# A change to a kernel

A Trainium2 kernel in raw Bass. Each change is traced through the code before it is run; then its result is given, and at the end why.

## The inputs

From the reference program:

~~~python
D_MODEL = 1024
BATCH = 1
SEQ = 256
DEPTH = 1
DEC_BATCH = 8
DEC_SEQ = 4
PAST_LEN = 2048
PAGE_SIZE = 128
ML_H = 4
ML_DK = 128
ML_DV = 128
ML_W = ML_H * ML_DV
MLSTM_CHUNK = 64
GD_H = 4
GD_DK = 128
GD_DV = 128
GD_W = GD_H * GD_DV
GD_CONV_CH = 2 * GD_H * GD_DK + GD_W
CONV_W = 4
GDN_CHUNK = 64
XA_H = 4
XA_DH = 128
XA_W = XA_H * XA_DH
MEM_LEN = 256
N_GROUPS = 4
EXPERTS_PER_GROUP = 4
N_EXPERTS = N_GROUPS * EXPERTS_PER_GROUP
TOP_K_IN_GROUP = 2
D_EXPERT = 512
EPS = 1e-6
IN_SIZES = (ML_H * ML_DK, ML_H * ML_DK, ML_W, ML_H, ML_H, ML_W,
            GD_CONV_CH, GD_H, GD_H, GD_W,
            XA_W,
            D_MODEL, D_MODEL, D_MODEL)
N_IN = sum(IN_SIZES)
kernel_name = 'hybrid_mlstm_gdn_memxattn_hmoe_step'
~~~

The reference program's inputs, by name, type and shape:

~~~text
x_prompt: float32 [1, 256, 1024]
x_sample: float32 [8, 4, 1024]
mem_prompt: float32 [1, 256, 1024]
cache_mem_k: float32 [1, 8, 256, 4, 128]
cache_mem_v: float32 [1, 8, 256, 4, 128]
state_mlstm_C: float32 [1, 8, 4, 128, 128]
state_mlstm_n: float32 [1, 8, 4, 128]
state_mlstm_m: float32 [1, 8, 4]
state_gdn_S: float32 [1, 8, 4, 128, 128]
state_gdn_conv: float32 [1, 8, 3, 1536]
norm_mix: float32 [1, 1024]
w_in: float32 [1, 1024, 7696]
b_igate: float32 [1, 4]
b_fgate: float32 [1, 4]
mlstm_norm: float32 [1, 512]
conv_w: float32 [1, 4, 1536]
a_log: float32 [1, 4]
dt_bias: float32 [1, 4]
gdn_norm: float32 [1, 128]
mem_norm: float32 [1, 1024]
w_mem_kv: float32 [1, 1024, 1024]
w_br_mlstm: float32 [1, 512, 1024]
w_br_gdn: float32 [1, 512, 1024]
w_br_xattn: float32 [1, 512, 1024]
w_out: float32 [1, 1024, 1024]
norm_ffn: float32 [1, 1024]
w_router_group: float32 [1, 1024, 4]
b_router_group: float32 [1, 4]
w_router_expert: float32 [1, 1024, 16]
b_router_expert: float32 [1, 16]
w_exp_gate: float32 [1, 16, 1024, 512]
w_exp_up: float32 [1, 16, 1024, 512]
w_exp_down: float32 [1, 16, 512, 1024]
final_norm: float32 [1024]
~~~

## The kernel

This version passes the check below. Parts that the changes do not touch are left out, as marked.

~~~python
from contextlib import ExitStack
import numpy as np
import concourse.bass as bass
from concourse import mybir
F32 = mybir.dt.float32
I32 = mybir.dt.int32
ALU = mybir.AluOpType
ACT = mybir.ActivationFunctionType
AX = mybir.AxisListType
D = 1024
KD = D // 128
SEQ, NB, DS = 256, 8, 4
NS = NB * DS
T = SEQ + NS
TILES = [(0, 128), (128, 128), (SEQ, NS)]
H, DH = 4, 128
W = H * DH
# ... lines 18 to 25 left out
G, EG = 4, 4
E = G * EG
SLOTS = 64
EPS = 1e-6
NEG = -1e30
RING, UNIT = 6, 4096
RING0 = 4
NSCRAP = 40
ARENA, SMALL = 19056, 1620
QSCALE = DH ** -0.5
PASSES = -(-T // SLOTS)
# ... lines 37 to 45 left out
C_ID, C_NEGP, C_NEGS, C_LVL = 0, 128, 256, 288
C_SEL = C_LVL + LEVELS * 128
C_BROW = C_SEL + H * 128
C_BCOL = C_BROW + NB * NS
C_IOTA = C_BCOL + NB
C_TRI = C_IOTA + SLOTS
# ... lines 52 to 58 stand in the diff
    t[:, C_ID:C_ID + 128] = s == l
    t[:, C_NEGP:C_NEGP + 128] = np.where((s // L == l // L) & (s <= l), 0, NEG)
    t[:NS, C_NEGS:C_NEGS + NS] = np.where((s // DS == l // DS) & (s <= l), 0, NEG)[:NS, :NS]
# ... lines 62 to 75 left out
def bc(ap, *shape):
    return ap.to_broadcast(list(shape))
def build(nc, a, out):
    ctx = ExitStack()
    def sb(name, *shape):
        return ctx.enter_context(nc.sbuf_tensor(name, list(shape), F32))
    def sem(name):
        return ctx.enter_context(nc.semaphore(name))
    ring = sb("ring", 128, RING, UNIT)
    cst = sb("cst", 128, C_N)
    ones = sb("ones", 128, 128)
    hT = sb("hT", 128, KD, T)
    brT = [sb(f"brT{j}", 128, H, T) for j in range(3)]
    small = sb("small", 128, SMALL)
    arena = sb("arena", 128, ARENA)
    flag = ctx.enter_context(nc.sbuf_tensor("flag", [1, 1], I32))
    PS = ctx.enter_context(nc.psum_tensor("PS", [128, 8, 512], F32))
    ident = cst[:, C_ID:C_ID + 128]
    at = [0]
    def tiny(*shape):
        n = int(np.prod(shape[1:]))
        v = small[0:shape[0], at[0]:at[0] + n]
        at[0] += n
        assert at[0] <= SMALL
        if len(shape) == 3:
            v = v.rearrange("p (a b) -> p a b", b=shape[2])
        if len(shape) == 4:
            v = v.rearrange("p (a b c) -> p a b c", b=shape[2], c=shape[3])
        return v
    def place(start, *shape):
        n = int(np.prod(shape[1:]))
        assert start + n <= ARENA, (start, shape)
        v = arena[0:shape[0], start:start + n]
        if len(shape) == 3:
            v = v.rearrange("p (a b) -> p a b", b=shape[2])
        if len(shape) == 4:
            v = v.rearrange("p (a b c) -> p a b c", b=shape[2], c=shape[3])
        return v, start + n
# ... lines 114 to 120 left out
    gffn = tiny(128, KD)
# ... lines 122 to 126 left out
    cols = tiny(128, 3, 8, H)
    hs4 = tiny(128, 12, H)
    nst = tiny(128, NB * H + H)
    rst = tiny(128, 3)
    negmax = tiny(128, H)
    psumx = tiny(128, H)
# ... lines 133 to 139 stand in the diff
        return full[b], n + 1
    def bank_of(name):
        return PS[:, uses[name][0], :]
    def freed(name):
        return free[uses[name][0]]
    dve_step, act_step = sem("dve_step"), sem("act_step")
    steps = {"dve": 0, "act": 0}
    def dstep(ins):
        steps["dve"] += 1
        ins.then_inc(dve_step, 1)
        nc.vector.wait_ge(dve_step, steps["dve"])
# ... lines 151 to 155 left out
    def sg(name):
        if name not in S:
            S[name] = sem(name)
        return S[name]
# ... lines 160 to 190 left out
    gout, p = place(p, 128, 3, W)
# ... lines 192 to 206 left out
    rset, _ = place(p - 640, H, T)
# ... lines 208 to 260 left out
    Ss[1], q = spare(q, 128, NB, DH)
    Ss[2], q = spare(0, 128, NB, DH)
# ... lines 263 to 282 stand in the diff
    oh2 = tiny(128, 3, 4)
    rtmp = tiny(128, 3, 4)
    rt1 = tiny(128, 12, 3)
    msk = tiny(128, 3, E)
    cmb = tiny(128, 3, E)
    rkm = tiny(128, 3, E)
# ... lines 289 to 294 stand in the diff
    ROW_I, ROW_F, ROW_A, ROW_B = (R0[:, j, :] for j in range(4))
    ROW_Z, ROW_E = R1[:, 0:2, :], R1[:, 2:4, :]
# ... lines 297 to 309 left out
    units = []
# ... lines 311 to 315 left out
    for kind, j, n in (("br", 0, 0), ("gate", 0, 0), ("gate", 0, 1), ("gate", 2, 0), ("br", 2, 0), ("gate", 2, 1),
                       ("gate", 1, 0), ("gate", 1, 1), ("br", 1, 0)):
# ... lines 318 to 325 left out
    unit_no = {name: n for n, (name, _) in enumerate(units)}
    unit_last = {}
    def unit_ready(name):
        n = unit_no[name]
# ... lines 330 to 365 stand in the diff
    def gtaken(kind, j, p, g):
        b, n = g_order(kind, j, p, g)
        return free[b], n
# ... lines 369 to 377 stand in the diff
        return full[g_uses[(kind, j)][0]]
    def gfree(kind, j):
        return free[g_uses[(kind, j)][0]]
# ... lines 381 to 386 left out
    def _(pe):
        def use(name, b):
            uses[name] = (b, count[b])
            if count[b]:
                pe.wait_ge(free[b], count[b])
            count[b] += 1
            return PS[:, b, :]
# ... lines 394 to 445 left out
        for hf in range(2):
# ... lines 447 to 517 left out
        for t, (t0, n) in enumerate(TILES):
# ... lines 519 to 618 left out
        for t, (t0, n) in enumerate(TILES):
# ... lines 620 to 729 left out
        for t, (t0, n) in enumerate(TILES):
# ... lines 731 to 820 left out
            else:
# ... lines 822 to 838 left out
                for b in range(NB):
                    for h in range(H):
                        pe.matmul(o[hp[h], 0:DH], qdm[:, h, b, :], Ss[h][:, b, :], start=(b == 0), stop=False,
                                  skip_group_check=True)
                pe.wait_ge(*taken("vn2"))
                for h in range(H):
                    ins = pe.matmul(o[hp[h], 0:DH], QKT[0:n, hc[h]], vn[0:n, hv[h]], start=False, stop=True,
                                    skip_group_check=True)
# ... lines 847 to 879 left out
        for nn in range(2):
# ... lines 881 to 902 left out
        def keep_busy(n):
            for _ in range(n):
                pe.matmul(PS[:, 3, :], ident, cst[:, 0:512], start=True, stop=True)
# ... lines 906 to 908 left out
        pe.wait_ge(free[3], count[3])
        keep_busy(4)
        for t, (t0, n) in enumerate(TILES):
# ... lines 912 to 920 left out
        pe.wait_ge(sg("msk"), 1)
        pe.wait_ge(sg("ones"), 1)
        o = use("rank", 2)
        for t, (t0, n) in enumerate(TILES):
            for u in range(t + 1):
                ins = pe.matmul(o[0:n, E * t:E * t + E],
                                cst[0:n, C_TRI:C_TRI + n] if u == t else ones[:, 0:n],
                                msk[0:TILES[u][1], u, :], start=(u == 0), stop=(u == t))
# ... lines 929 to 979 stand in the diff
                    o = gbank("aT", e)
                    for c in range(2):
                        ins = pe.transpose(o[:, 128 * c:128 * c + 128], actb[:, e % 2, 128 * c:128 * c + 128], ident)
                    ins.then_inc(gfull("aT", e), 1)
# ... lines 984 to 990 stand in the diff
                    o = gbank("dn", 2 * pr_ + nn)
# ... lines 992 to 1028 stand in the diff
        def load_unit(n, name, src):
            sp.dma_start(unit(name).rearrange("p (c n) -> p c n", c=src.shape[1]), src) \
                .then_inc(ring_full[n % RING0], 16)
        sp.dma_start(ident, a["table"][:, C_ID:C_ID + 128]).then_inc(sg("id_in"), 16)
        for j in (3, 4):
            sp.dma_start(xin[:, j, :], a["mem_prompt"][0, 128 * (j - 3):128 * (j - 2), :]).then_inc(sg(f"xin{j}"), 16)
        r = 0
        for x, n in ((a["norm_mix"][0], KD), (a["mem_norm"][0], KD), (a["mlstm_norm"][0], H),
                     (a["gdn_norm"][0], 1)):
            sp.dma_start(vrow[r:r + n, :], x.rearrange("(r c) -> r c", c=128)).then_inc(sg("vrow_in"), 16)
# ... lines 1039 to 1041 left out
        for k in range(0, KD, 2):
            sp.dma_start(unit("kvK")[:, 512 * k:512 * k + 1024].rearrange("p (c n) -> p c n", c=2),
                         units[0][1][:, k:k + 2, :]).then_inc(ring_full[0] if k == 6 else sg(f"kvK{k // 2}"), 16)
        for j, (t0, n) in enumerate(TILES):
            x = a["x_prompt"][0, t0:t0 + n, :] if j < 2 else a["x_sample"].rearrange("b s d -> (b s) d")
            sp.dma_start(xin[0:n, j, :], x).then_inc(sg(f"xin{j}"), 16)
        load_unit(1, *units[1])
        sp.dma_start(cst[:, C_NEGP:C_N], a["table"][:, C_NEGP:C_N]).then_inc(sg("cst_in"), 16)
        sp.dma_start(wg[:, :, 0:8], w_in[:, O_IF:O_IF + 8].rearrange("(c p) n -> p c n", p=128)) \
# ... lines 1051 to 1098 stand in the diff
            sp.dma_start(y, x2[0:n, t, :]).then_inc(sg("y_out"), 16)
        sp.wait_ge(sg("y_out"), 48)
    @block.gpsimd
    def _(pool):
        small_in = sg("small_in")
        for dst, src in ((bias4[:, 0:1], a["b_igate"][0]), (bias4[:, 1:2], a["b_fgate"][0]),
                         (bias4[:, 2:3], a["dt_bias"][0]), (bias4[:, 3:4], a["a_log"][0])):
# ... lines 1106 to 1112 stand in the diff
        pool.dma_start(crow[0:NB * HIST, :], a["state_gdn_conv"][0].rearrange("b s c -> (b s) c")) \
            .then_inc(sg("crow_in"), 16)
        pool.dma_start(crow[NB * HIST:, :], a["conv_w"][0]).then_inc(sg("crow_in"), 16)
# ... lines 1116 to 1129 left out
        pool.wait_ge(sg("rows"), 1)
# ... lines 1131 to 1175 left out
        for h in range(H):
            pool.wait_ge(sg("Ssd"), h + 1)
            pool.dma_start(out["S_s"][0, :, h].rearrange("b k v -> k b v"), Ss[h]).then_inc(sg("Ss_out"), 16)
        pool.wait_ge(sg("Ss_out"), 16 * H)
        pool.wait_ge(sg("Sp_out"), 16)
        pool.wait_ge(*filled(("hbT", 2)))
        for t, (t0, n) in enumerate(TILES):
            x = a["x_prompt"][0, t0:t0 + n, :] if t < 2 else a["x_sample"].rearrange("b s d -> (b s) d")
# ... lines 1184 to 1189 stand in the diff
    @block.scalar
    def _(act):
        def run(o, i, f, **kw):
            return act.activation(o, i, f, **kw)
# ... lines 1194 to 1204 left out
        def copy_out(name, o, i, scale=1.0, wait=True):
            if wait:
                act.wait_ge(*filled(name))
            run(o, i, ACT.Copy, scale=scale).then_inc(freed(name), 1)
# ... lines 1209 to 1221 left out
        for hf in range(2):
# ... lines 1223 to 1229 left out
        run(ROW_E, ROW_E, ACT.Ln, bias=1.0).then_inc(sg("rowL"), 1)
        for t, (t0, n) in enumerate(TILES):
            rows_out("q", t, q_t, 1.0)
        for t, (t0, n) in enumerate(TILES):
            rows_out("k", t, k_t, QSCALE)
        act.wait_ge(sg("rowX"), 1)
        run(STK_EN, ROW_M, ACT.Exp, scale=-1.0)
# ... lines 1237 to 1241 left out
        for t, (t0, n) in enumerate(TILES):
# ... lines 1243 to 1252 left out
        for t, (t0, n) in enumerate(TILES):
# ... lines 1254 to 1303 left out
        for t, (t0, n) in enumerate(TILES):
# ... lines 1305 to 1310 left out
        for t, (t0, n) in enumerate(TILES):
# ... lines 1312 to 1364 left out
        for t, (t0, n) in enumerate(TILES):
# ... lines 1366 to 1417 left out
        for nn in range(2):
# ... lines 1419 to 1423 left out
        def rms_x2(t, n, where):
            astep(run(where[0:n, :], x2[0:n, t, :], ACT.Square, accum_out=rst[0:n, t:t + 1]))
            astep(run(rst[0:n, t:t + 1], rst[0:n, t:t + 1], ACT.Ln, scale=1.0 / D, bias=EPS))
            run(rst[0:n, t:t + 1], rst[0:n, t:t + 1], ACT.Exp, scale=-0.5).then_inc(sg("rst"), 1)
# ... lines 1428 to 1451 stand in the diff
                    act.wait_ge(sg("ea_free"), it * 4 + (e + 1))
# ... lines 1453 to 1479 stand in the diff
        cp = dve.tensor_copy
        marks = [0]
        def mark(sem_, n=1):
            marks[0] = (marks[0] + 1) % NSCRAP
            dve.memset(scrap[:, marks[0]:marks[0] + 1], 0.0).then_inc(sem_, n)
        dve.wait_ge(*filled("vec"))
        cp(vecT, bank_of("vec")[:, 0:NV]).then_inc(freed("vec"), 1)
        dve.wait_ge(*taken("vec"))
        for j in (3, 4, 0, 1, 2):
            n = NS if j == 2 else 128
            if j == 0:
                for i, (_, m) in enumerate(TILES):
                    dve.wait_ge(sg("rstd"), i + 1)
                    ts(xin[0:m, i, :], xin[0:m, i, :], rstd[0:m, i:i + 1], None, ALU.mult).then_inc(sg("x_norm"), 1)
            for hf in range(2):
                g0 = (V_MEM if j > 2 else V_MIX) + 4 * hf
                dst = memT[:, 4 * hf:4 * hf + 4, 128 * (j - 3):128 * (j - 2)] if j > 2 else \
                    hT[:, 4 * hf:4 * hf + 4, TILES[j][0]:TILES[j][0] + n]
                dve.wait_ge(*filled(("xT", j, hf)))
                tt(dst, bank_of(("xT", j, hf))[:, 0:4 * n].rearrange("p (c l) -> p c l", c=4),
                   bc(vecT[:, g0:g0 + 4].unsqueeze(2), 128, 4, n), ALU.mult).then_inc(freed(("xT", j, hf)), 1)
# ... lines 1501 to 1544 left out
        for t, (t0, n) in enumerate(TILES):
# ... lines 1546 to 1561 left out
        for t, (t0, n) in enumerate(TILES):
# ... lines 1563 to 1571 left out
        for t, (t0, n) in enumerate(TILES):
            for j, name in enumerate(("cols", "dec")):
                src = bank_of(name)[0:n, 128 * t:128 * t + 128].rearrange("p (q f) -> p q f", f=32)[:, :, 0:H]
# ... lines 1575 to 1578 left out
        for t, (t0, n) in enumerate(TILES):
# ... lines 1580 to 1604 left out
        for t, (t0, n) in enumerate(TILES):
# ... lines 1606 to 1801 left out
        for t, (t0, n) in enumerate(TILES):
# ... lines 1803 to 1933 left out
        for nn in range(2):
# ... lines 1935 to 1945 left out
        for t, (t0, n) in enumerate(TILES):
            for nn in range(2):
                name = (("out", nn), t)
                dve.wait_ge(*filled(name))
                if t < 2:
                    xx = x2[:, t, 512 * nn:512 * nn + 512]
                    ins = tt(xx, xx, bank_of(name), ALU.add)
                else:
                    for c in range(4):
                        xx = x2[0:NS, t, 512 * nn + 128 * c:512 * nn + 128 * c + 128]
# ... lines 1956 to 1961 left out
        for t, (t0, n) in enumerate(TILES):
# ... lines 1963 to 1970 left out
        for t, (t0, n) in enumerate(TILES):
# ... lines 1972 to 1974 left out
        first = cst[:, C_FIRST:C_FIRST + 3 * EG]
        flat = lambda x: x.rearrange("p t e -> p (t e)")
        w4 = lambda x: bc(x.unsqueeze(2), 128, 3, 4)
# ... lines 1978 to 1983 left out
        tt(rtmp, LG[:, :, 0:G], w4(rt1[:, 0, :]), ALU.subtract).then_inc(sg("lge"), 1)
        le = LG[:, :, G:20].rearrange("p t (g e) -> p t g e", g=G)
        lesel = rkm[:, :, 0:4]
        by_group = lambda x: x.rearrange("p t (g e) -> p t g e", g=G)
        chosen = bc(oh.unsqueeze(3), 128, 3, G, EG)
# ... lines 1989 to 1991 left out
        dstep(stt(lesel, oh1, NEG, lesel, ALU.mult, ALU.add))
        best(oh3, lesel, rt1[:, 2, :])
# ... lines 1994 to 1999 stand in the diff
        dve.wait_ge(sg("top_r"), 1)
        dstep(ts(rt1[:, 6, :], rt1[:, 5, :], 1.0, None, ALU.add))
# ... lines 2002 to 2050 stand in the diff
                    dve.wait_ge(sg("ea"), it * 4 + (e + 1))
                    stt(ee, ee, 1.0, gbank("gu", e)[:, 0:256], ALU.add, ALU.mult).then_inc(sg("silu"), 1)
                    dve.wait_ge(sg("silu"), it * 4 + (e + 1))
                    stt(ab, ee, 0.5, gbank("gu", e)[:, 256:512], ALU.mult, ALU.mult).then_inc(sg("act"), 1)
# ... lines 2055 to 2103 stand in the diff
            stt(x2[0:n, t, :], x2[0:n, t, :], rst[0:n, t:t + 1], gfin[0:n, :], ALU.mult, ALU.mult) \
                .then_inc(sg("y"), 1)
# ... lines 2106 to 2112 left out
def kernel(**inputs):
# ... lines 2114 to 2122 left out
    a["table"] = nc.dram_tensor("in_table", (128, C_ALL), F32, kind="ExternalInput").ap()
# ... lines 2124 to 2128 left out
~~~

## The check

Each version is built for the chip and then run in the instruction-level simulator with its race detector on. The run must end, and the outputs must be finite and agree with the reference within bounds. A version can fail by a data race, a semaphore race, a deadlock, NaN or inf, wrong values, a read of memory that it has not written, or a refusal by the build. The simulator fills memory that was never written with NaN and refuses most reads of bytes that still belong to an earlier tile.

## Change 1, to the kernel above

~~~diff
--- before.py
+++ after.py
@@ -52,7 +52,9 @@
 C_FIRST = C_TRI + 128
 C_N = C_FIRST + 3 * EG
 C_RST = C_N
-C_ALL = C_RST + T
+C_Z = C_RST + T
+C_ALL = C_Z + D
+NONE = 4096.0
 def constants():
     t = np.zeros((128, C_ALL), np.float32)
     s, l = np.arange(128)[:, None], np.arange(128)[None, :]
@@ -133,7 +135,7 @@
     COL_RS, COL_W, COL_IW, COL_EN, COL_G, COL_B, COL_EG, COL_KD = range(8)
     full = [sem(f"full{b}") for b in range(8)]
     free = [sem(f"free{b}") for b in range(8)]
-    ring_full = [sem(f"ring_full{s}") for s in range(RING)]
+    ring_full = [sem(f"ring_full{s}") for s in range(RING + 2)]
     uses, count = {}, [0] * 8
     def filled(name):
         b, n = uses[name]
@@ -263,20 +265,29 @@
     Ss[3], q = spare(q, 128, NB, DH)
     vnb[1], q = spare(q, NS, NB, DH)
     x2, p = place(ARENA - 3 * D, 128, 3, D)
+    sid = ctx.enter_context(nc.sbuf_tensor("sid", [128, 6], mybir.dt.uint32))
+    xrows = nc.dram_tensor("moe_in", (E * SLOTS, D), F32, kind="Internal").ap()
+    zrows = nc.dram_tensor("moe_out", (E * SLOTS, D), F32, kind="Internal").ap()
     h2p, p = place(0, 128, 3, D)
     h2T, p = place(p, 128, KD, T)
-    Pm, p = place(p, 128, 3, E * SLOTS)
-    Pw, p = place(p, 128, 3, E * SLOTS)
-    PwT, p = place(p, 128, E // 2, T)
-    hg, p = place(p, 128, KD, 4 * SLOTS)
+    PAIRS_AT = 3 * D + 4 * SLOTS * KD + D
+    hg, p = place(3 * D, 128, KD, 4 * SLOTS)
+    xg0, p = place(p, 128, D)
+    assert p <= PAIRS_AT
+    xg1, p = place(PAIRS_AT + 2 * UNIT, 128, D)
     assert p <= ARENA - 3 * D
+    xg = [xg0, xg1]
+    gat = ring[:, 0:2, :].rearrange("p a b -> p (a b)")[:, 0:6 * D].rearrange("p (t k n) -> p t k n", t=3, k=2)
     gfin = hT[:, :, :].rearrange("p a b -> p (a b)")[:, 0:D]
-    ysum = hT[:, :, :].rearrange("p a b -> p (a b)")[:, D:D + 256]
-    outp, p = place(3 * D, 128, D)
-    ea, p = place(p, 128, 2, 256)
-    actb, p = place(p, 128, 2, 256)
+    outp = [hT[:, :, :].rearrange("p a b -> p (a b)")[:, D:2 * D],
+            brT[2][:, :, :].rearrange("p a b -> p (a b)")[:, 0:D]]
+    actb = brT[0][:, :, :].rearrange("p a b -> p (a b)")[:, 512:1024].rearrange("p (a b) -> p a b", a=2)
     actT = [brT[0][:, :, :].rearrange("p a b -> p (a b)")[:, 256 * j:256 * j + 256] for j in range(2)]
-    pws = [brT[1][:, :, :].rearrange("p a b -> p (a b)")[:, T * j:T * j + T] for j in range(2)]
+    route = brT[1][:, :, :].rearrange("p a b -> p (a b)")
+    sel = route[:, 0:6 * E].rearrange("p (t k e) -> p t k e", t=3, k=2)
+    prod = route[:, 6 * E:12 * E].rearrange("p (t k e) -> p t k e", t=3, k=2)
+    slot0, rank2, past, sidf, w_in_pass = (route[:, 12 * E + 8 * j:12 * E + 8 * j + 6] for j in range(5))
+    ea = route[:, 256:768].rearrange("p (a b) -> p a b", a=2)
     LG = tiny(128, 3, 20)
     oh = tiny(128, 3, 4)
     oh1 = tiny(128, 3, 4)
@@ -289,6 +300,7 @@
     le4 = tiny(128, 3, E)
     wr = tiny(128, KD, 20)
     scrap = tiny(1, NSCRAP)
+    tick = tiny(1, 1)
     oh3 = tiny(128, 3, 4)
     le12 = tiny(128, 12)
     R0, R1, R2 = (brT[j][0:H] for j in range(3))
@@ -330,36 +342,40 @@
         return ring_full[n % RING0], 16 * (n // RING0 + 1)
     def unit(name):
         return ring[:, unit_no[name] % RING0, :]
-    GROUP = [("hg", j, 4 + j) for j in range(4)]
+    GROUP = []
     for pr_ in range(2):
         e0, e1 = 2 * pr_, 2 * pr_ + 1
+        GROUP += [("xT", 2 * pr_, (5, 7)[pr_]), ("xT", 2 * pr_ + 1, (6, 5)[pr_])]
         GROUP += [("gu", e0, 0), ("gu", e1, 1), ("aT", e0, 2), ("aT", e1, 2)]
         GROUP += [("dn", 2 * pr_, 3), ("dn", 2 * pr_ + 1, 4)]
-        GROUP += [("y", 5 * pr_ + j, 5 + (5 * pr_ + j) % 3) for j in range(5)]
     g_uses, g_count = {}, [0] * 8
     for kind, j, b in GROUP:
         g_uses[(kind, j)] = (b, g_count[b])
         g_count[b] += 1
-    SLOT_T = [3, 3, 2, 0, 0, 0, 0, 0]
     g_base = [0] * 8
-    UPG = 12
-    G_UNITS = [("g", 0), ("u", 0), ("g", 1), ("u", 1), ("d", 0), ("d", 1),
-               ("g", 2), ("u", 2), ("g", 3), ("u", 3), ("d", 2), ("d", 3)]
-    g_unit = {x: n for n, x in enumerate(G_UNITS)}
-    G_LAST = [("gu", 0), ("gu", 0), ("gu", 1), ("gu", 1), ("dn", 1), ("dn", 1),
-              ("gu", 2), ("gu", 2), ("gu", 3), ("gu", 3), ("dn", 3), ("dn", 3)]
-    G_SLOTS = [4, 5, 2, 3, 0, 1]
+    G_PAIRS = [("gu", 0), ("gu", 1), ("d", 0), ("gu", 2), ("gu", 3), ("d", 1)]
+    PAIR_SLOTS = [4, 2, 6, 0]
+    NPAIR = len(PAIR_SLOTS)
     slot_before = [max((n for n in range(NU) if n % RING0 == s_), default=-1) if s_ < RING0 else -1
-                   for s_ in range(RING)]
-    def gslot(x):
-        return G_SLOTS[g_unit[x] % RING]
-    def gready(x, p, g):
-        s_ = gslot(x)
+                   for s_ in range(8)]
+    def pair_no(kind, e, g):
+        return 6 * g + G_PAIRS.index(("gu", e) if kind in "gu" else ("d", e // 2))
+    def gslot(kind, e, g):
+        return PAIR_SLOTS[pair_no(kind, e, g) % NPAIR] + ((kind == "u") if kind in "gu" else e % 2)
+    def gunits(s_):
+        if s_ < RING:
+            return ring[:, s_:s_ + 2, :]
+        return arena[:, PAIRS_AT:PAIRS_AT + 2 * UNIT].rearrange("p (a b) -> p a b", a=2)
+    def gunit(kind, e, g):
+        s_ = gslot(kind, e, g)
+        return ring[:, s_, :] if s_ < RING else arena[:, PAIRS_AT + (s_ - RING) * UNIT:PAIRS_AT + (s_ - RING + 1) * UNIT]
+    def gready(kind, e, p, g):
+        s_ = gslot(kind, e, g)
         before = slot_before[s_] // RING0 + 1
-        return ring_full[s_], (4 * p + g) * (16 * UPG // RING) + 16 * (before + g_unit[x] // RING + 1)
+        return ring_full[s_], p * (16 * 6 * G // NPAIR) + 16 * (before + pair_no(kind, e, g) // NPAIR + 1)
     def g_order(kind, j, p, g):
         b, n = g_uses[(kind, j)]
-        return b, (4 * p + g) * g_count[b] + (p * SLOT_T[b]) + (g_base[b] + n)
+        return b, (4 * p + g) * g_count[b] + (g_base[b] + n)
     def gfilled(kind, j, p, g):
         b, n = g_order(kind, j, p, g)
         return full[b], n + 1
@@ -369,9 +385,6 @@
     def moved(kind, j, p, g):
         b, n = g_order(kind, j, p, g)
         return free[b], n + 1
-    def t_order(e, p):
-        b = e % 3
-        return b, p * (4 * g_count[b] + SLOT_T[b]) + (g_base[b] - SLOT_T[b] + e // 3)
     def gbank(kind, j):
         return PS[:, g_uses[(kind, j)][0], :]
     def gfull(kind, j):
@@ -929,51 +942,39 @@
         for u, (t0, n) in enumerate(TILES):
             ins = pe.matmul(o[0:1, 3 * E:4 * E], ones[0:n, 0:1], msk[0:n, u, :], start=(u == 0), stop=(u == 2))
         ins.then_inc(full[2], 1)
-        keep_busy(3)
-        def slots_T(p=None):
-            for e in range(E // 2):
-                if e % (EG // 2) == 0:
-                    pe.wait_ge(sg("Pm"), (0 if p is None else p * G) + (2 * e // EG + 1))
-                if p is None:
-                    o = use(("PwT", e), e % 3)
-                else:
-                    b, n = t_order(e, p)
-                    pe.wait_ge(free[b], n)
-                    o = PS[:, b, :]
-                for t, (t0, n) in enumerate(TILES):
-                    ins = pe.transpose(o[:, t0:t0 + n], Pw[0:n, t, 128 * e:128 * e + 128], ident[0:n, 0:n])
-                ins.then_inc(full[e % 3], 1)
-                if p is None and e % 2:
-                    keep_busy(1)
-        slots_T()
+        keep_busy(12)
         for b in range(8):
             g_base[b] = count[b]
+        def turn_slots(pr_, p, g):
+            pe.wait_ge(sg(f"xg{pr_}"), 16 * (4 * p + (g + 1)))
+            for hf in range(2):
+                pe.wait_ge(*gtaken("xT", 2 * pr_ + hf, p, g))
+                o = gbank("xT", 2 * pr_ + hf)
+                for c in range(4):
+                    ins = pe.transpose(o[:, 128 * c:128 * c + 128],
+                                       xg[pr_][:, 512 * hf + 128 * c:512 * hf + 128 * c + 128], ident)
+                ins.then_inc(gfull("xT", 2 * pr_ + hf), 1)
         def group(p, g):
-            for j in range(4):
-                pe.wait_ge(*gtaken("hg", j, p, g))
-                o = gbank("hg", j)
-                for c in (2 * j, 2 * j + 1):
-                    for t, (t0, n) in enumerate(TILES):
-                        ins = pe.matmul(o[:, 256 * (c % 2):256 * (c % 2) + 256], h2p[0:n, t, 128 * c:128 * c + 128],
-                                        Pm[0:n, t, bass.ds(g * 256, 256)], start=(t == 0), stop=(t == 2))
-                ins.then_inc(gfull("hg", j), 1)
+            if g == 0:
+                turn_slots(0, p, 0)
+                turn_slots(1, p, 0)
             for pr_ in range(2):
                 for e in (2 * pr_, 2 * pr_ + 1):
-                    pe.wait_ge(*gready(("g", e), p, g))
-                    pe.wait_ge(*gready(("u", e), p, g))
+                    pe.wait_ge(*gready("g", e, p, g))
+                    pe.wait_ge(*gready("u", e, p, g))
                     pe.wait_ge(*gtaken("gu", e, p, g))
                     o = gbank("gu", e)
-                    s0 = gslot(("g", e))
+                    w = gunits(gslot("g", e, g))
                     for k in range(KD):
-                        if e == 0 and k % 2 == 0:
-                            pe.wait_ge(*moved("hg", k // 2, p, g))
+                        if e % 2 == 0 and k % 4 == 0:
+                            pe.wait_ge(*moved("xT", 2 * pr_ + k // 4, p, g))
                         for hf in range(2):
                             ins = pe.matmul(o[64 * hf:64 * hf + 64, :], hg[:, k, 64 * e:64 * e + 64],
-                                            ring[:, s0:s0 + 2, 512 * k + 256 * hf:512 * k + 256 * hf + 256],
+                                            w[:, :, 512 * k + 256 * hf:512 * k + 256 * hf + 256],
                                             start=(k == 0), stop=(k == KD - 1))
                     ins.then_inc(gfull("gu", e), 1)
-                if pr_ == 1:
-                    scatter(0, p, g)
+                if g < G - 1:
+                    turn_slots(pr_, p, g + 1)
                 for e in (2 * pr_, 2 * pr_ + 1):
                     pe.wait_ge(sg("act"), (4 * p + g) * 4 + (e + 1))
                     pe.wait_ge(*gtaken("aT", e, p, g))
@@ -984,7 +985,7 @@
                 for e in (2 * pr_, 2 * pr_ + 1):
                     pe.wait_ge(*moved("aT", e, p, g))
                 for x in range(2):
-                    pe.wait_ge(*gready(("d", 2 * pr_ + x), p, g))
+                    pe.wait_ge(*gready("d", 2 * pr_ + x, p, g))
                 for nn in range(2):
                     pe.wait_ge(*gtaken("dn", 2 * pr_ + nn, p, g))
                 for nn in range(2):
@@ -992,37 +993,18 @@
                     for c in range(4):
                         hf, cc = c // 2, c % 2
                         for x in range(2):
-                            w = ring[:, gslot(("d", 2 * pr_ + x)), D * c + 512 * nn:D * c + 512 * nn + 512]
+                            w = gunit("d", 2 * pr_ + x, g)[:, D * c + 512 * nn:D * c + 512 * nn + 512]
                             ins = pe.matmul(o[64 * x:64 * x + 64, :],
                                             actT[x][:, 128 * cc + 64 * hf:128 * cc + 64 * hf + 64], w,
                                             start=(c == 0), stop=(c == 3))
                     ins.then_inc(gfull("dn", 2 * pr_ + nn), 1)
-            scatter(1, p, g)
-        def scatter(pr_, p, g):
-            pe.wait_ge(sg("pws"), (4 * p + g) * 2 + (pr_ + 1))
-            for nn in range(2):
-                pe.wait_ge(*moved("dn", 2 * pr_ + nn, p, g))
-                for t, (t0, n) in enumerate(TILES[0:2]):
-                    j = 5 * pr_ + 2 * nn + t
-                    pe.wait_ge(*gtaken("y", j, p, g))
-                    pe.matmul(gbank("y", j), pws[pr_][:, t0:t0 + n], outp[:, 512 * nn:512 * nn + 512],
-                              start=True, stop=True).then_inc(gfull("y", j), 1)
-            j = 5 * pr_ + 4
-            pe.wait_ge(*gtaken("y", j, p, g))
-            for nn in range(2):
-                for c in range(4):
-                    ins = pe.matmul(gbank("y", j)[NS * c:NS * c + NS, 128 * nn:128 * nn + 128], pws[pr_][:, SEQ:T],
-                                    outp[:, 512 * nn + 128 * c:512 * nn + 128 * c + 128], start=True, stop=True,
-                                    skip_group_check=True)
-            ins.then_inc(gfull("y", j), 1)
-        with pe.Fori(0, G) as g:
+        for g in range(G):
             group(0, g)
         pe.wait_ge(sg("flag"), 1)
         most = pe.value_load(flag[0:1, 0:1], min_val=0, max_val=T)
         with pe.If(most > SLOTS):
             with pe.Fori(1, PASSES) as p:
-                slots_T(p)
-                with pe.Fori(0, G) as g:
+                for g in range(G):
                     group(p, g)
     @block.sync
     def _(sp):
@@ -1051,48 +1033,52 @@
             .then_inc(sg("wg_in"), 16)
         sp.dma_start(wg[:, :, 8:16], w_in[:, O_GAB:O_GAB + 8].rearrange("(c p) n -> p c n", p=128)) \
             .then_inc(sg("wg_in"), 16)
+        zrow = a["table"][:, C_Z:C_Z + D].unsqueeze(1)
         for n, (name, src) in enumerate(units[2:], 2):
             if n >= RING0:
                 sp.wait_ge(*filled(unit_last[units[n - RING0][0]]))
             load_unit(n, name, src)
-        def load_group(p, g, first):
-            for u, (kind, e) in enumerate(G_UNITS):
-                if first and G_SLOTS[u % RING] >= RING0 and u < RING:
-                    if u == 0:
-                        sp.wait_ge(*filled(("hbT", 2)))
-                        sp.wait_ge(sg("Ss_out"), 16 * H)
-                elif first and u < RING:
-                    sp.wait_ge(*filled(unit_last[units[slot_before[G_SLOTS[u]]][0]]))
-                elif u < RING:
-                    kd_, j = G_LAST[u + UPG - RING]
-                    b, n = g_uses[(kd_, j)]
-                    sp.wait_ge(full[b], prev_order(kd_, j, p, g))
+            if unit_no["gout"] <= n < unit_no["gout"] + 2:
+                r = 512 * (n - unit_no["gout"])
+                sp.dma_start(xrows[r:r + 512, :].rearrange("(p c) n -> p c n", p=128), bc(zrow, 128, 4, D)) \
+                    .then_inc(sg("zeroed"), 16)
+        def last_reader(q, p):
+            g, j = divmod(q, 6)
+            kind, e = G_PAIRS[j]
+            return gfilled("gu", e, p, g) if kind == "gu" else gfilled("dn", 2 * e + 1, p, g)
+        def load_pairs(p):
+            first = isinstance(p, int)
+            for q in range(6 * G):
+                g, j = divmod(q, 6)
+                kind, e = G_PAIRS[j]
+                s_ = PAIR_SLOTS[q % NPAIR]
+                if q >= NPAIR:
+                    sp.wait_ge(*last_reader(q - NPAIR, p))
+                elif not first:
+                    sp.wait_ge(*last_reader(q - NPAIR + 6 * G, p - 1))
+                elif s_ == 4:
+                    sp.wait_ge(*filled(("hbT", 2)))
+                    sp.wait_ge(sg("Ss_out"), 16 * H)
+                elif s_ == 6:
+                    sp.wait_ge(*filled((("out", 1), 2)))
                 else:
-                    sp.wait_ge(*gfilled(*G_LAST[u - RING], p, g))
-                w = {"g": "w_exp_gate", "u": "w_exp_up", "d": "w_exp_down"}[kind]
-                if kind == "d":
-                    src = a[w][0, bass.ds(g * EG + e, 1)].rearrange("e (c p) n -> p (e c) n", p=128)
-                else:
-                    src = a[w][0, bass.ds(g * EG + e, 1)].rearrange("e (p c) n -> p (e c) n", p=128)
-                sp.dma_start(ring[:, gslot((kind, e)), :].rearrange("p (c n) -> p c n", c=4 if kind == "d" else 8),
-                             src).then_inc(ring_full[gslot((kind, e))], 16)
-        def prev_order(kind, j, p, g):
-            b, n = g_uses[(kind, j)]
-            if isinstance(g, int):
-                if g:
-                    return (4 * p + (g - 1)) * g_count[b] + p * SLOT_T[b] + (g_base[b] + n + 1)
-                return (4 * p - 1) * g_count[b] + (p - 1) * SLOT_T[b] + (g_base[b] + n + 1)
-            return (4 * p + g) * g_count[b] + p * SLOT_T[b] + (g_base[b] + n + 1 - g_count[b])
-        load_group(0, 0, True)
-        with sp.Fori(1, G) as g:
-            load_group(0, g, False)
+                    for x in (s_, s_ + 1):
+                        sp.wait_ge(*filled(unit_last[units[slot_before[x]][0]]))
+                for kd_, ex in ((("g", e), ("u", e)) if kind == "gu" else (("d", 2 * e), ("d", 2 * e + 1))):
+                    w = a[{"g": "w_exp_gate", "u": "w_exp_up", "d": "w_exp_down"}[kd_]][0, EG * g + ex]
+                    if kd_ == "d":
+                        src = w.rearrange("(c p) n -> p c n", p=128)
+                    else:
+                        src = w.rearrange("(p c) n -> p c n", p=128)
+                    sp.dma_start(gunit(kd_, ex, g).rearrange("p (c n) -> p c n", c=4 if kd_ == "d" else 8),
+                                 src).then_inc(ring_full[gslot(kd_, ex, g)], 16)
+        load_pairs(0)
         sp.wait_ge(sg("flag"), 1)
         most = sp.value_load(flag[0:1, 0:1], min_val=0, max_val=T)
         with sp.If(most > SLOTS):
             with sp.Fori(1, PASSES) as p:
-                load_group(p, 0, False)
-                with sp.Fori(1, G) as g:
-                    load_group(p, g, False)
+                sp.wait_ge(sg("added"), p)
+                load_pairs(p)
         for t, (t0, n) in enumerate(TILES):
             y = out["y_prompt"][0, t0:t0 + n, :] if t < 2 else out["y_sample"].rearrange("b s d -> (b s) d")
             sp.wait_ge(sg("y"), t + 1)
@@ -1106,7 +1092,7 @@
             pool.dma_start(dst, src.rearrange("(n a) -> n a", a=1)).then_inc(small_in, 16)
         pool.dma_start(brb[:, 0:G], a["b_router_group"][0].partition_broadcast(128)).then_inc(small_in, 16)
         pool.dma_start(brb[:, G:20], a["b_router_expert"][0].partition_broadcast(128)).then_inc(small_in, 16)
-        pool.dma_start(rset, a["table"][0:H, C_RST:C_ALL]).then_inc(small_in, 16)
+        pool.dma_start(rset, a["table"][0:H, C_RST:C_RST + T]).then_inc(small_in, 16)
         pool.dma_start(m0, a["state_mlstm_m"][0].rearrange("b h -> h b"), allow_slow_non_contiguous=True) \
             .then_inc(small_in, 16)
         pool.dma_start(gffn, a["norm_ffn"][0].rearrange("(p c) -> p c", c=KD)).then_inc(small_in, 16)
@@ -1184,6 +1170,65 @@
             pool.dma_start(x2[0:n, t, :], x).then_inc(sg("x2_in"), 16)
         pool.wait_ge(*filled((("out", 1), 2)))
         pool.dma_start(gfin, a["final_norm"].partition_broadcast(128)).then_inc(sg("gfin_in"), 16)
+        def waited(p):
+            if not isinstance(p, int):
+                pool.tensor_tensor(tick, tick, tick, ALU.mult)
+        def scatter_rows():
+            for t, (t0, n) in enumerate(TILES):
+                for k in range(2):
+                    pool.indirect_dma_start(xrows, bass.IndirectOffsetOnAxis(sid[0:n, 2 * t + k:2 * t + k + 1], 0),
+                                            h2p[0:n, t, :], None, bounds_check=E * SLOTS - 1, oob_is_err=False) \
+                        .then_inc(sg("x_out"), 16)
+        def gather_rows(signal):
+            for t, (t0, n) in enumerate(TILES):
+                for k in range(2):
+                    pool.indirect_dma_start(gat[0:n, t, k, :], None, zrows,
+                                            bass.IndirectOffsetOnAxis(sid[0:n, 2 * t + k:2 * t + k + 1], 0),
+                                            bounds_check=E * SLOTS - 1, oob_is_err=False) \
+                        .then_inc(sg(f"{signal}{t}"), 16)
+        def pair_rows(rows, pr_, g):
+            r = SLOTS * (EG * g + 2 * pr_)
+            return rows[r:r + 2 * SLOTS, :]
+        def read_slots(pr_, p, g):
+            waited(p)
+            pool.dma_start(xg[pr_], pair_rows(xrows, pr_, g)).then_inc(sg(f"xg{pr_}"), 16)
+        def slots_group(p, g):
+            if g == 0:
+                pool.wait_ge(sg("x_out"), 96 * (p + 1))
+                read_slots(0, p, 0)
+                read_slots(1, p, 0)
+                for pr_ in range(2):
+                    pool.wait_ge(*gfilled("xT", 2 * pr_ + 1, p, 0))
+                    read_slots(pr_, p, 1)
+            for pr_ in range(2):
+                if g + 2 < G:
+                    pool.wait_ge(*gfilled("xT", 2 * pr_ + 1, p, g + 1))
+                    read_slots(pr_, p, g + 2)
+                for nn in range(2):
+                    pool.wait_ge(*moved("dn", 2 * pr_ + nn, p, g))
+                waited(p)
+                pool.dma_start(pair_rows(zrows, pr_, g), outp[pr_]).then_inc(sg(f"z_out{pr_}"), 16)
+            if g == G - 1:
+                for pr_ in range(2):
+                    pool.wait_ge(sg(f"z_out{pr_}"), 16 * G * (p + 1))
+                waited(p)
+        pool.memset(tick, 0.0)
+        pool.wait_ge(sg("zeroed"), 32)
+        pool.wait_ge(sg("sid"), 1)
+        scatter_rows()
+        for g in range(G):
+            slots_group(0, g)
+        pool.wait_ge(sg("flag"), 1)
+        most = pool.value_load(flag[0:1, 0:1], min_val=0, max_val=T)
+        with pool.If(most > SLOTS):
+            with pool.Fori(1, PASSES) as p:
+                gather_rows("gat")
+                pool.wait_ge(sg("sid"), p + 1)
+                waited(p)
+                scatter_rows()
+                for g in range(G):
+                    slots_group(p, g)
+        gather_rows("last")
         for s, n in (("kv_out", 32), ("memk_out", 32), ("m_out", 32), ("n_out", 32), ("tail_out", 32),
                      ("gfin_in", 16), ("wr_in", 32)):
             pool.wait_ge(sg(s), n)
@@ -1428,24 +1473,14 @@
         act.preload_act_table_set("natural_log_exp_and_others")
         for t, (t0, n) in enumerate(TILES):
             act.wait_ge(sg("x2"), t + 1)
-            rms_x2(t, n, Pm[:, 0, :])
+            rms_x2(t, n, outp[0])
         act.wait_ge(sg("lge"), 1)
         run(rtmp, rtmp, ACT.Exp).then_inc(sg("lge_r"), 1)
         act.wait_ge(sg("top"), 1)
         run(rt1[:, 5, :], rt1[:, 4, :], ACT.Exp).then_inc(sg("top_r"), 1)
-        def slots_out(p=None):
-            for e in range(E // 2):
-                b, k = uses[("PwT", e)] if p is None else t_order(e, p)
-                act.wait_ge(full[b], k + 1)
-                run(PwT[:, e, :], PS[:, b, 0:T], ACT.Copy).then_inc(free[b], 1)
-        slots_out()
         act.preload_act_table_set("exp_and_others")
         def group(p, g):
             it = 4 * p + g
-            for pr_ in range(2):
-                act.wait_ge(sg("pws_free"), it * 2 + (pr_ + 1))
-                run(pws[pr_], PwT[:, bass.ds(g * 2 + pr_, 1), :].rearrange("p a t -> p (a t)"), ACT.Copy) \
-                    .then_inc(sg("pws"), 1)
             for pr_ in range(2):
                 for e in (2 * pr_, 2 * pr_ + 1):
                     act.wait_ge(*gfilled("gu", e, p, g))
@@ -1453,27 +1488,27 @@
                     run(ea[:, e % 2, :], gbank("gu", e)[:, 0:256], ACT.Tanh, scale=0.5).then_inc(sg("ea"), 1)
                 for e in (2 * pr_, 2 * pr_ + 1):
                     act.wait_ge(*gfilled("aT", e, p, g))
-                    if e < 2:
-                        act.wait_ge(sg("act_free"), it * 4 + (e + 1))
-                    else:
+                    if e >= 2:
                         act.wait_ge(*gfilled("dn", 1, p, g))
+                    elif g or not isinstance(p, int):
+                        act.wait_ge(*gfilled("dn", 3, p, g - 1))
                     run(actT[e % 2], gbank("aT", e)[:, 0:256], ACT.Copy).then_inc(gfree("aT", e), 1)
                 act.wait_ge(*gfilled("dn", 2 * pr_, p, g))
-                act.wait_ge(sg("outp_free"), it * 2 + (pr_ + 1))
-                run(outp[:, 0:512], gbank("dn", 2 * pr_), ACT.Copy).then_inc(gfree("dn", 2 * pr_), 1)
-        with act.Fori(0, G) as g:
+                if g or not isinstance(p, int):
+                    act.wait_ge(sg(f"z_out{pr_}"), it * 16)
+                run(outp[pr_][:, 0:512], gbank("dn", 2 * pr_), ACT.Copy).then_inc(gfree("dn", 2 * pr_), 1)
+        for g in range(G):
             group(0, g)
         act.wait_ge(sg("flag"), 1)
         most = act.value_load(flag[0:1, 0:1], min_val=0, max_val=T)
         with act.If(most > SLOTS):
             with act.Fori(1, PASSES) as p:
-                slots_out(p)
-                with act.Fori(0, G) as g:
+                for g in range(G):
                     group(p, g)
         act.preload_act_table_set("natural_log_exp_and_others")
         for t, (t0, n) in enumerate(TILES):
-            act.wait_ge(sg("x3"), 1 + t // 2)
-            rms_x2(t, n, Pw[:, 0, :])
+            act.wait_ge(sg("x3"), t + 1)
+            rms_x2(t, n, xg[0])
     @block.vector
     def _(dve):
         tt, ts, stt = dve.tensor_tensor, dve.tensor_scalar, dve.scalar_tensor_tensor
@@ -1994,6 +2029,40 @@
         tt(rt1[:, 4, :], rt1[:, 2, :], rt1[:, 1, :], ALU.subtract).then_inc(sg("top"), 1)
         dstep(tt(oh2, oh1, oh3, ALU.add))
         tt(by_group(msk), bc(oh2.unsqueeze(2), 128, 3, G, EG), chosen, ALU.mult).then_inc(sg("msk"), 1)
+        for k, o in enumerate((oh1, oh3)):
+            ins = tt(sel[:, :, k, :].rearrange("p t (g e) -> p t g e", g=G), bc(o.unsqueeze(2), 128, 3, G, EG), chosen,
+                     ALU.mult)
+        dstep(ins)
+        dstep(tt(prod, sel, bc(cst[:, C_IOTA:C_IOTA + E].unsqueeze(1).unsqueeze(1), 128, 3, 2, E), ALU.mult))
+        dstep(dve.tensor_reduce(slot0, prod.rearrange("p t k e -> p (t k) e"), AX.X, ALU.add))
+        dstep(ts(slot0, slot0, float(SLOTS), None, ALU.mult))
+        dstep(dve.memset(rkm, 0.0))
+        def slot_ids(p):
+            dstep(ts(past, rank2, float(SLOTS), NONE, ALU.is_ge, ALU.mult))
+            if not isinstance(p, int):
+                dstep(ts(sidf, rank2, 0.0, NONE, ALU.is_lt, ALU.mult))
+                dstep(tt(past, past, sidf, ALU.add))
+            dstep(tt(sidf, rank2, slot0, ALU.add))
+            tt(sid[:, :], sidf, past, ALU.add).then_inc(sg("sid"), 1)
+        def pass_weights():
+            for k in range(2):
+                ins = ts(w_in_pass.rearrange("p (t k) -> p k t", k=2)[:, k, :],
+                         past.rearrange("p (t k) -> p k t", k=2)[:, k, :], 0.0, None, ALU.is_equal)
+            dstep(ins)
+            for k in range(2):
+                ins = tt(w_in_pass.rearrange("p (t k) -> p k t", k=2)[:, k, :],
+                         w_in_pass.rearrange("p (t k) -> p k t", k=2)[:, k, :], rt1[:, 6 + k, :], ALU.mult)
+            dstep(ins)
+        dve.wait_ge(*filled("rank"))
+        for t, (t0, n) in enumerate(TILES):
+            ins = cp(rkm[0:n, t, :], bank_of("rank")[0:n, E * t:E * t + E])
+        dstep(ins)
+        dstep(tt(prod, bc(rkm.unsqueeze(2), 128, 3, 2, E), sel, ALU.mult))
+        dstep(dve.tensor_reduce(rank2, prod.rearrange("p t k e -> p (t k) e"), AX.X, ALU.add))
+        slot_ids(0)
+        dstep(dve.tensor_reduce(rt1[0:1, 11, 0:1], bank_of("rank")[0:1, 3 * E:4 * E], AX.X, ALU.max))
+        cp(flag[0:1, 0:1], rt1[0:1, 11, 0:1]).then_inc(sg("flag"), 1)
+        mark(freed("rank"), 1)
         dve.wait_ge(sg("lge_r"), 1)
         dstep(dve.tensor_reduce(rt1[:, 3, :], rtmp, AX.X, ALU.add))
         dstep(dve.reciprocal(rt1[:, 3, :], rt1[:, 3, :]))
@@ -2002,49 +2071,29 @@
         dstep(dve.reciprocal(rt1[:, 6, :], rt1[:, 6, :]))
         dstep(tt(rt1[:, 6, :], rt1[:, 6, :], rt1[:, 3, :], ALU.mult))
         dstep(tt(rt1[:, 7, :], rt1[:, 6, :], rt1[:, 5, :], ALU.mult))
-        dstep(tt(rtmp, oh1, w4(rt1[:, 6, :]), ALU.mult))
-        dstep(tt(le4[:, :, 0:4], oh3, w4(rt1[:, 7, :]), ALU.mult))
-        dstep(tt(rtmp, rtmp, le4[:, :, 0:4], ALU.add))
-        dstep(tt(by_group(cmb), bc(rtmp.unsqueeze(2), 128, 3, G, EG), chosen, ALU.mult))
-        dstep(dve.memset(rkm, 0.0))
-        dve.wait_ge(sg("msk"), 1)
-        dve.wait_ge(*filled("rank"))
-        for t, (t0, n) in enumerate(TILES):
-            stt(rkm[0:n, t, :], bank_of("rank")[0:n, E * t:E * t + E], 1.0, msk[0:n, t, :], ALU.add, ALU.mult)
-        dstep(dve.tensor_reduce(rt1[0:1, 11, 0:1], bank_of("rank")[0:1, 3 * E:4 * E], AX.X, ALU.max))
-        cp(flag[0:1, 0:1], rt1[0:1, 11, 0:1]).then_inc(sg("flag"), 1)
-        mark(freed("rank"), 1)
-        def choices(p):
-            k = 0
-            def then(ins):
-                nonlocal k
-                k += 1
-                ins.then_inc(sg("choice"), 1)
-                dve.wait_ge(sg("choice"), (1 + 2 * G) * p + k)
-            then(ts(le4, rkm, -1.0, None, ALU.add))
-            for q in range(G):
-                es = slice(EG * q, EG * q + EG)
-                cols = slice(EG * SLOTS * q, EG * SLOTS * (q + 1))
-                for src, by, dst, op in ((None, le4, Pm, ALU.is_equal), (Pm, cmb, Pw, ALU.mult)):
-                    for t, (t0, n) in enumerate(TILES):
-                        x = bc(cst[0:n, C_IOTA:C_IOTA + SLOTS].unsqueeze(1), n, EG, SLOTS) if src is None \
-                            else src[0:n, t, cols].rearrange("p (e j) -> p e j", e=EG)
-                        ins = tt(dst[0:n, t, cols].rearrange("p (e j) -> p e j", e=EG), x,
-                                 bc(by[0:n, t, es].unsqueeze(2), n, EG, SLOTS), op)
-                    then(ins)
-                mark(sg("Pm"))
-        choices(0)
-        mark(sg("pws_free"), 2)
-        dstep(dve.memset(ysum, 0.0))
+        pass_weights()
         mark(sg("ea_free"), 2)
-        mark(sg("act_free"), 2)
-        mark(sg("outp_free"), 1)
+        def add_rows(signal, p):
+            for t, (t0, n) in enumerate(TILES):
+                dve.wait_ge(sg(f"{signal}{t}"), 32 * p)
+                xx = x2[0:n, t, :]
+                dstep(stt(xx, gat[0:n, t, 0, :], w_in_pass[0:n, 2 * t:2 * t + 1], xx, ALU.mult, ALU.add))
+                ins = stt(xx, gat[0:n, t, 1, :], w_in_pass[0:n, 2 * t + 1:2 * t + 2], xx, ALU.mult, ALU.add)
+                if signal == "last":
+                    ins.then_inc(sg("x3"), 1)
+                else:
+                    dstep(ins)
+        def slots_out(pr_, p, g):
+            for hf in range(2):
+                j = 2 * pr_ + hf
+                dve.wait_ge(*gfilled("xT", j, p, g))
+                tt(hg[:, 4 * hf:4 * hf + 4, 128 * pr_:128 * pr_ + 128], gbank("xT", j).rearrange("p (c l) -> p c l", c=4),
+                   bc(gffn[:, 4 * hf:4 * hf + 4].unsqueeze(2), 128, 4, 128), ALU.mult).then_inc(gfree("xT", j), 1)
         def group(p, g):
             it = 4 * p + g
-            for j in range(4):
-                dve.wait_ge(*gfilled("hg", j, p, g))
-                tt(hg[:, 2 * j:2 * j + 2, :], gbank("hg", j).rearrange("p (c l) -> p c l", c=2),
-                   bc(gffn[:, 2 * j:2 * j + 2].unsqueeze(2), 128, 2, 256), ALU.mult).then_inc(gfree("hg", j), 1)
+            if g == 0:
+                slots_out(0, p, 0)
+                slots_out(1, p, 0)
             for pr_ in range(2):
                 for e in (2 * pr_, 2 * pr_ + 1):
                     ee, ab = ea[:, e % 2, :], actb[:, e % 2, :]
@@ -2055,49 +2104,26 @@
                     dve.wait_ge(sg("act"), it * 4 + (e + 1))
                     mark(gfree("gu", e), 1)
                     mark(sg("ea_free"), 1)
-                if pr_ == 1:
-                    add_y(0, p, g)
+                if g < G - 1:
+                    slots_out(pr_, p, g + 1)
                 dve.wait_ge(*gfilled("dn", 2 * pr_ + 1, p, g))
-                dve.wait_ge(sg("outp_free"), it * 2 + (pr_ + 1))
-                cp(outp[:, 512:1024], gbank("dn", 2 * pr_ + 1)).then_inc(gfree("dn", 2 * pr_ + 1), 1)
-            add_y(1, p, g)
-            mark(sg("act_free"), 4)
-            mark(sg("pws_free"), 2)
-        def add_y(pr_, p, g):
-            it = 4 * p + g
-            for nn in range(2):
-                for t in range(2):
-                    j = 5 * pr_ + 2 * nn + t
-                    dve.wait_ge(*gfilled("y", j, p, g))
-                    xx = x2[:, t, 512 * nn:512 * nn + 512]
-                    tt(xx, xx, gbank("y", j), ALU.add).then_inc(gfree("y", j), 1)
-            j = 5 * pr_ + 4
-            dve.wait_ge(*gfilled("y", j, p, g))
-            tt(ysum, ysum, gbank("y", j)[:, 0:256], ALU.add).then_inc(gfree("y", j), 1)
-            mark(sg("outp_free"), 1)
-        with dve.Fori(0, G) as g:
+                if g or not isinstance(p, int):
+                    dve.wait_ge(sg(f"z_out{pr_}"), it * 16)
+                cp(outp[pr_][:, 512:1024], gbank("dn", 2 * pr_ + 1)).then_inc(gfree("dn", 2 * pr_ + 1), 1)
+        for g in range(G):
             group(0, g)
         dve.wait_ge(sg("flag"), 1)
         most = dve.value_load(flag[0:1, 0:1], min_val=0, max_val=T)
         with dve.If(most > SLOTS):
             with dve.Fori(1, PASSES) as p:
-                for e in (2, 3):
-                    dve.wait_ge(*moved("dn", e, p - 1, G - 1))
-                dve.wait_ge(*moved("y", 9, p - 1, G - 1))
-                ts(rkm, rkm, -float(SLOTS), None, ALU.add).then_inc(sg("shift"), 1)
-                dve.wait_ge(sg("shift"), p)
-                choices(p)
-                with dve.Fori(0, G) as g:
+                add_rows("gat", p)
+                mark(sg("added"), 1)
+                dstep(ts(rank2, rank2, -float(SLOTS), None, ALU.add))
+                slot_ids(p)
+                pass_weights()
+                for g in range(G):
                     group(p, g)
-        mark(sg("x3"), 1)
-        dve.wait_ge(sg("x3"), 1)
-        ytmp = Pw[0:NS, 2, :]
-        for nn in range(2):
-            for c in range(4):
-                ins = cp(ytmp[:, 512 * nn + 128 * c:512 * nn + 128 * c + 128],
-                         ysum[NS * c:NS * c + NS, 128 * nn:128 * nn + 128])
-        dstep(ins)
-        tt(x2[0:NS, 2, :], x2[0:NS, 2, :], ytmp, ALU.add).then_inc(sg("x3"), 1)
+        add_rows("last", 1)
         dve.wait_ge(sg("gfin_in"), 16)
         for t, (t0, n) in enumerate(TILES):
             dve.wait_ge(sg("rst"), 4 + t)
~~~

### Trace

1. The hunks, in diff order.
- Constants: `C_Z` adds D table columns; `NONE = 4096.0`.
- `ring_full` grows to 8 semaphores.
- Layout: `sid`, DRAM `xrows`/`zrows`, and `hg`, `xg`, `gat`, `outp`, `actb`, `ea`, `sel`, `prod` replace `Pm`, `Pw`, `PwT`, `ysum`, `pws`. `tick` joins `small`.
- Schedule: `GROUP` uses xT on banks 5, 6, 7, 5. Weight pairs use slots 4, 2, 6, 0.
- PE: `turn_slots` replaces the selection matmuls; the scatter matmuls are removed.
- SP: zero fill, then `load_pairs`.
- Pool: indirect scatter and gather, slot reads, `z_out`.
- ACT: `z_out` waits and new scratch.
- DVE: slot ids, pass weights, `add_rows`, `slots_out`.

2. Arena layout. `h2p` is 0..3072, `h2T` 3072..5376, `hg` 3072..5120 and `xg0` 5120..6144, so `p <= PAIRS_AT` holds at 6144. The pair slot is 6144..14336 and `xg1` 14336..15360; x2 starts at 15984. Can `xg0` or `hg` overwrite a live `h2T`? Pool issues the first read after `sid` reaches 1, and DVE raises that after `filled("rank")`, behind PE's routing matmuls. `hg` is written later still. The overlap is ordered.

3. SBUF bytes per partition. ring 98304, hT 9216, three brT 13824, small 6480, arena 76224 and ones 512 make 204560. `cst` is 1268 + 128·LEVELS floats, and LEVELS is not printed. With 6 it is 8144 bytes, giving 212704, and 7 would already exceed the about 208 KiB usable in the passing version. `flag` and `sid` add 28 bytes, or 64 if each rounds to 32, giving 212768. It fits. `tick` adds one column of `small`; the full sum of `tiny` calls is left out, so that assertion stays unresolved.

4. Aliases. `outp[0]` is hT columns 1024..2047 of 2304, disjoint from `gfin`. `route` fields end at 230 and `ea` starts at 256. `actT` ends at 512, where `actb` begins. ACT squares into `outp[0]` after `x2`; DVE first writes its half long after consuming `rst`. The new names do not collide.

5. Slot ids. `sel` is oh1 or oh3 times the chosen group, and iota columns 0..15 times `sel` reduce to the expert number, times 64. The old `(rank + 1) * msk` minus 1 compared with iota shows that rank starts at zero. Rank 5, expert 3 gives 197; rank 64 gives at least 4160, above 1023, hence skipped. In later passes a negative rank also gains 4096, and the sum stays positive. Each RAW on DVE (`past`, `sidf`, `rank2`, `slot0`) sits behind `dstep`. `rkm` is zeroed, so rows 32..127 of tile 2 are defined. The uint32 output comes from fp32 values below 2^24, exactly representable.

6. Scatter. SP's two 512-row zero DMAs cover all 1024 rows and Pool waits `zeroed` 32. Unit number "gout" and table lines 62..75 are left out. Six scatters add 96, matching `96 * (p + 1)`. Each (expert, rank) is unique, so no destination repeats in one DMA, which the Trainium skill's DMA page warns against.

7. Feature order. The old selection matmul took `h2p` columns 128c.. and multiplied by `gffn`; the transposes take the same columns. `pair_rows` starts at 64·(4g+2pr), and `hg` columns 128·pr + 64·x are expert 2pr+x. These agree.

8. Banks. Bank 5 serves xT0 (n=0) and xT3 (n=1), two per group. PE order is xT0 g0, xT3 g0, xT0 g1, xT3 g1, matching the ordinals. Can DVE block it? DVE runs `slots_out(0,p,0)` before `(1,p,0)`, and later `(pr,g+1)` after the silu work and before its dn wait, while PE turns them before aT. No cycle appears. Overwriting `hg` for g+1 follows `ea`, which ACT raised after `gu` filled, so PE had finished reading. Bank 2 begins after DVE frees rank.

9. xg reuse. Group 0 loads both, then `gfilled("xT",1)` and `("xT",3)` allow group 1; group g loads g+2 after g+1 was transposed. The PE threshold 16·(g+1) is thus met by a single DMA in flight. At g=3 nothing more is read. The semaphore does not mix two transfers.

10. Weights. Pair q uses slot q%4: q=0 in 4, 1 in 2, 2 in 6, 3 in 0, 23 in 0. Each slot receives six loads per pass, and p·96 matches. At q=4, SP waits for gu1, the... correction: q-4=0 is `("gu",0)`, the reader of slot 4. At q=6 the wait is q=2, `("d",0)`, through dn1, after dn0 in PE order. For pass p, q=0 waits on q=20 of p-1, also slot 4. Slot 6 first waits for the last output matmul; other old arena readers lie in omitted lines, and nothing printed shows a live one.

11. Output staging. At `it`, both writers of `outp[pr]` wait `z_out{pr}` at 16·it, exactly the previous stores; at 0 they have no store to outwait. For actT, e<2 waits dn3 of the previous group and e>=2 waits dn1. actb reuse follows DVE's wait on dn1 or dn3, which PE fills after the aT transposes. Pool stores after both halves moved. The removed `outp_free` and `act_free` waits are covered.

12. Gather. `gat` takes 6144 floats of ring slots 0 and 1, last holding q=23. Pool has waited `moved("dn",3)`, so PE is finished, and both `z_out` reach 64. Are skipped rows NaN? They keep finite weight data from q=23, and their `w_in_pass` is 0, so they contribute 0. In later passes SP waits `added` p before reloading, and DVE waits `gat{t}` at 32p before changing `sid`.

13. Tail. Last `add_rows` raises x3 to 1, 2, 3; ACT squares into dead `xg[0]`, and DVE waits `rst` 4+t. `tick` is touched by Pool alone on partition 0, so one Q7 core. The Trainium skill's GPSIMD page places the stale-read hazard between different cores; here the same core serves every access. That is the least comfortable access, mainly in the overflow passes.

14. Forecast: the riskiest new access is the gather into ring slots 0 and 1, closed by `moved("dn", 3)`, the `z_out` waits and `added`. Residual risk lies in `tick`, the unseen `small` total and omitted arena users. A pass is the likelier result.

Verdict before the run: it passes the check (chance of passing: 73 in 100).

### Result

The version deadlocked.

~~~text
DeadlockException: Deadlock detected!
simulate(): machine quiescent with 22 timeline(s) still parked — deadlock:
  core 0 I-4378: parked on SemWait { wait: SyncWait { sync_type: semaphore, id: 186, ant_name: Some("y"), wait_mode: sem_ge_imm, wait_value: Some(1), wait_reg: None }, receive_overhead_ns: 0 }
  core 0 I-5669: parked on SemWait { wait: SyncWait { sync_type: semaphore, id: 241, ant_name: Some("x3"), wait_mode: sem_ge_imm, wait_value: Some(1), wait_reg: None }, receive_overhead_ns: 8 }
  core 0 I-7262: parked on SemWait { wait: SyncWait { sync_type: semaphore, id: 124, ant_name: Some("dve_step"), wait_mode: sem_ge_imm, wait_value: Some(149), wait_reg: None }, receive_overhead_ns: 7 }
[cut]
~~~

## Trying a fix

The DVE is parked on `dve_step` at 149; ACT's `x3` wait and SP's `y` wait follow from that. The rest is cut. `dstep` takes its threshold from the build-time counter `steps["dve"]`. The change calls it inside the vector engine's `dve.If(most > SLOTS)`: six times in `add_rows("gat", p)`, once for `rank2`, four in `slot_ids(p)`, twice in `pass_weights()`. A skipped branch raises nothing, yet the first `dstep` of `add_rows("last", 1)` counts those 13. Likely 135 steps precede the branch, so 136 is reached. On a taken branch, later passes would reuse thresholds already met. One repair is to count the steps in the loop apart, by pass. The removed `choices` did so with `choice`; touching only the tail would leave later passes unordered.

~~~diff
--- before.py
+++ after.py
@@ -2038,20 +2038,28 @@
         dstep(ts(slot0, slot0, float(SLOTS), None, ALU.mult))
         dstep(dve.memset(rkm, 0.0))
+        pass_steps = [0]
+        def pstep(ins, p):
+            if isinstance(p, int):
+                dstep(ins)
+            else:
+                pass_steps[0] += 1
+                ins.then_inc(sg("pass_step"), 1)
+                dve.wait_ge(sg("pass_step"), 13 * (p - 1) + pass_steps[0])
         def slot_ids(p):
-            dstep(ts(past, rank2, float(SLOTS), NONE, ALU.is_ge, ALU.mult))
+            pstep(ts(past, rank2, float(SLOTS), NONE, ALU.is_ge, ALU.mult), p)
             if not isinstance(p, int):
-                dstep(ts(sidf, rank2, 0.0, NONE, ALU.is_lt, ALU.mult))
-                dstep(tt(past, past, sidf, ALU.add))
-            dstep(tt(sidf, rank2, slot0, ALU.add))
+                pstep(ts(sidf, rank2, 0.0, NONE, ALU.is_lt, ALU.mult), p)
+                pstep(tt(past, past, sidf, ALU.add), p)
+            pstep(tt(sidf, rank2, slot0, ALU.add), p)
             tt(sid[:, :], sidf, past, ALU.add).then_inc(sg("sid"), 1)
-        def pass_weights():
+        def pass_weights(p):
             for k in range(2):
                 ins = ts(w_in_pass.rearrange("p (t k) -> p k t", k=2)[:, k, :],
                          past.rearrange("p (t k) -> p k t", k=2)[:, k, :], 0.0, None, ALU.is_equal)
-            dstep(ins)
+            pstep(ins, p)
             for k in range(2):
                 ins = tt(w_in_pass.rearrange("p (t k) -> p k t", k=2)[:, k, :],
                          w_in_pass.rearrange("p (t k) -> p k t", k=2)[:, k, :], rt1[:, 6 + k, :], ALU.mult)
-            dstep(ins)
+            pstep(ins, p)
         dve.wait_ge(*filled("rank"))
         for t, (t0, n) in enumerate(TILES):
@@ -2072,5 +2080,5 @@
         dstep(tt(rt1[:, 6, :], rt1[:, 6, :], rt1[:, 3, :], ALU.mult))
         dstep(tt(rt1[:, 7, :], rt1[:, 6, :], rt1[:, 5, :], ALU.mult))
-        pass_weights()
+        pass_weights(0)
         mark(sg("ea_free"), 2)
         def add_rows(signal, p):
@@ -2078,10 +2086,10 @@
                 dve.wait_ge(sg(f"{signal}{t}"), 32 * p)
                 xx = x2[0:n, t, :]
-                dstep(stt(xx, gat[0:n, t, 0, :], w_in_pass[0:n, 2 * t:2 * t + 1], xx, ALU.mult, ALU.add))
+                pstep(stt(xx, gat[0:n, t, 0, :], w_in_pass[0:n, 2 * t:2 * t + 1], xx, ALU.mult, ALU.add), p)
                 ins = stt(xx, gat[0:n, t, 1, :], w_in_pass[0:n, 2 * t + 1:2 * t + 2], xx, ALU.mult, ALU.add)
                 if signal == "last":
                     ins.then_inc(sg("x3"), 1)
                 else:
-                    dstep(ins)
+                    pstep(ins, p)
         def slots_out(pr_, p, g):
             for hf in range(2):
@@ -2119,7 +2127,8 @@
                 add_rows("gat", p)
                 mark(sg("added"), 1)
-                dstep(ts(rank2, rank2, -float(SLOTS), None, ALU.add))
+                pstep(ts(rank2, rank2, -float(SLOTS), None, ALU.add), p)
                 slot_ids(p)
-                pass_weights()
+                pass_weights(p)
+                assert pass_steps[0] == 13
                 for g in range(G):
                     group(p, g)
~~~

The tail's thresholds no longer include the branch's 13 steps, and each pass waits for its own thirteen increments. The assertion holds by 6 + 1 + 4 + 2. One more semaphore is needed; `x3` already has id 241, so the total of 256 is near and left-out lines may matter. The final sum and normalization run for the first time, and a race hidden behind the deadlock may show, as may `tick` if an overflow case is checked. A pass is likelier. Chance of passing: 77 in 100.

The patched version passed the check.

The run confirms that the tail no longer waits for increments of a skipped body; the patched version was not run on a chip. The patch cures the fault and gives up one semaphore, no part of the change. The messages place the branch as skipped, so the targets `13 * (p - 1) + pass_steps[0]` were likely not exercised and stay unproven. `PASSES` is 5, so a taken branch would have raised `dve_step` 52 times, and the wait for 149 would have been met.

## Why change 1 failed

A fixed wait target taken from a counter kept while the code is traced is right only where the increments traced up to that wait equal the increments that run up to it. The rule comes from the code. A chip would hang too, because the increments do not exist at run time. The former kernel also used `dstep` after its branch, but inside it waited only on targets written in `p`, such as `shift` at `p` and `choice` at `(1 + 2 * G) * p + k`.

The trace in hindsight. No step traced the skipped `If` on DVE. Step 5 says "Each RAW on DVE (`past`, `sidf`, `rank2`, `slot0`) sits behind `dstep`" without opening `dstep`, whose lines `steps["dve"] += 1` and `dve_step, steps["dve"]` are printed. Inside a taken branch, a `dstep` orders its instruction only on the first trip (not run). Step 13 went through the tail as "Last `add_rows` raises x3 to 1, 2, 3" and never counted the wait in front of the first increment. The removed `shift` and `choice` waits, both written in `p`, were a further hint that step 1 did not list. The doubts about `tick`, `small` and the arena that step 14 kept did not decide the case: the patched version keeps those lines.

To carry over. When a change moves a helper that counts steps in Python into a runtime `If` or `Fori`, compare its traced count with the executed increments for the skipped branch, the first trip and a later trip. Include the first use of the helper after the branch.
